# A change to a kernel

A Trainium2 kernel in Tile. Each change is traced through the code before it is run; then its result is given, and at the end why.

## The inputs

From the reference program:

~~~python
D_MODEL = 1024
BATCH = 1
SEQ = 1024
DEPTH = 1
DEC_BATCH = 1
DEC_SEQ = 64
PAST_LEN = 128
CHUNK = 64
N_GROUPS = 4
D_MIX = D_MODEL
GROUP_W = D_MIX // N_GROUPS
CONV_W = 31
DN_HEADS = 4
DN_HEAD_DIM = GROUP_W // DN_HEADS
DN_CONV = 4
POOL_WINDOWS = (2, 4, 8, 16)
POOL_GROUP = GROUP_W // 4
POOL_PREFIX = 15
SB_HEADS = 4
SB_HEAD_DIM = GROUP_W // SB_HEADS
SB_BLOCK = 128
SB_NEG = -1e30
D_FF = ((8 * D_MODEL // 3 + 255) // 256) * 256
N_MOD = 6
EPS = 1e-6
IN_CONV = 2 * GROUP_W
IN_DN_QKV = 3 * GROUP_W
IN_DN_GATE = GROUP_W
IN_DN_A = DN_HEADS
IN_DN_B = DN_HEADS
IN_POOL = GROUP_W
IN_SB = 3 * GROUP_W
D_IN = IN_CONV + IN_DN_QKV + IN_DN_GATE + IN_DN_A + IN_DN_B + IN_POOL + IN_SB
kernel_name = 'hybrid_streaming_encoder_step'
~~~

The reference program's inputs, by name, type and shape:

~~~text
x_prompt: float32 [1, 1024, 1024]
x_sample: float32 [1, 64, 1024]
c_prompt: float32 [1, 1024]
c_sample: float32 [1, 1024]
cache_conv: float32 [1, 1, 30, 256]
state_dn: float32 [1, 1, 4, 64, 64]
cache_dn_conv: float32 [1, 1, 3, 768]
cache_pool: float32 [1, 1, 15, 256]
cache_sb_k: float32 [1, 1, 4, 128, 64]
cache_sb_v: float32 [1, 1, 4, 128, 64]
w_ada: float32 [1, 1024, 6144]
b_ada: float32 [1, 6144]
norm_mix: float32 [1, 1024]
norm_ffn: float32 [1, 1024]
w_in: float32 [1, 1024, 2568]
w_out: float32 [1, 1024, 1024]
conv_dw_w: float32 [1, 31, 256]
conv_dw_b: float32 [1, 256]
conv_ln_g: float32 [1, 256]
conv_ln_b: float32 [1, 256]
dn_conv_w: float32 [1, 4, 768]
dn_a_log: float32 [1, 4]
dn_dt_bias: float32 [1, 4]
dn_norm_g: float32 [1, 64]
pool_w: float32 [1, 4, 64, 64]
pool_scale: float32 [1, 256]
sb_q_norm: float32 [1, 64]
sb_k_norm: float32 [1, 64]
ffn_w_gate: float32 [1, 1024, 2816]
ffn_w_up: float32 [1, 1024, 2816]
ffn_w_down: float32 [1, 2816, 1024]
~~~

## The kernel

This version passes the check below. Parts that the changes do not touch are left out, as marked.

~~~python
from contextlib import ExitStack
import concourse.bass as bass
import concourse.tile as tile
from concourse import mybir
from concourse._compat import with_exitstack
F32 = mybir.dt.float32
F32R = mybir.dt.float32r
I32 = mybir.dt.int32
ACTF = mybir.ActivationFunctionType
ALU = mybir.AluOpType
AX = mybir.AxisListType
PSUM = bass.MemoryType.PSUM
DRAM = bass.MemoryType.DRAM
EPS = 1e-6
NEG = -1e30
NCH = 4
LOOK = 1
LAG = 1
STB = 4
SILU_T = 14
DEFER = 2
SHIFT_DVE = (3, 6)
ADA_N = 1
ADA_B = 2
WIDE = 6
KT = 8
FT = 22
FCH = 2
SAMP_DN = 515
SAMP_CV = 542
SAMP_PL = 527
CONST_COLS = {}
VEC_COLS = {}
def _layout(table, items):
    o = 0
    for name, w in items:
        table[name] = (o, w)
        o += w
    return o
N_CONST = _layout(CONST_COLS, [
# ... lines 41 to 44 left out
N_VEC = _layout(VEC_COLS, [
# ... lines 46 to 48 left out
@with_exitstack
def hybrid_encoder_kernel(ctx: ExitStack, tc: tile.TileContext, io):
    nc = tc.nc
    P = 128
    class Half:
        pass
    HA, HB = Half(), Half()
    HA.name, HA.n, HA.chunks, HA.segs = "A", 512, [(0, 512)], [(0, 512, 0)]
    HB.name, HB.n, HB.chunks, HB.segs = "B", 576, [(0, 288), (288, 288)], [(0, 512, 0), (512, 64, 1)]
    HA.x, HB.x = io["xa"], io["xb"]
    HA.y, HB.y = io["ya"], io["yb"]
    HA.tt, HB.tt = [0, 128, 256, 384], [0, 128, 256, 384, 448]
    HA.row0, HB.row0 = 0, 512
    HA.samp, HB.samp = False, True
    const = ctx.enter_context(tc.tile_pool(name="const", bufs=1))
    xp = ctx.enter_context(tc.tile_pool(name="xp", bufs=1))
    act = ctx.enter_context(tc.tile_pool(name="act", bufs=1))
    gp = ctx.enter_context(tc.tile_pool(name="gp", bufs=1))
    wp = ctx.enter_context(tc.tile_pool(name="wp", bufs=2))
    st = ctx.enter_context(tc.tile_pool(name="st", bufs=STB))
    tp = ctx.enter_context(tc.tile_pool(name="tp", bufs=5))
    fp = ctx.enter_context(tc.tile_pool(name="fp", bufs=1))
    sb = ctx.enter_context(tc.tile_pool(name="sb", bufs=1))
    dn = ctx.enter_context(tc.tile_pool(name="dn", bufs=1))
    sm = ctx.enter_context(tc.tile_pool(name="sm", bufs=4))
    ps_mm = ctx.enter_context(tc.tile_pool(name="ps_mm", bufs=2, space=PSUM))
    ps_dn = ctx.enter_context(tc.tile_pool(name="ps_dn", bufs=2, space=PSUM))
    ps_cv = ctx.enter_context(tc.tile_pool(name="ps_cv", bufs=1, space=PSUM))
    ps_sb = ctx.enter_context(tc.tile_pool(name="ps_sb", bufs=1, space=PSUM))
    dr = ctx.enter_context(tc.tile_pool(name="dr", bufs=1, space=DRAM))
    def ST(name):
        return st.tile([P, 576], F32, tag="st", name=name)
    def TT(name):
        return tp.tile([P, 636], F32, tag="t", name=name)
    def SS(name):
        return sb.tile([P, 512], F32, tag="s", name=name, bufs=1)
    def PC(name):
        return ps_cv.tile([P, 512], F32, tag="cv", name=name)
    def PD(name):
        return ps_dn.tile([P, 512], F32, tag="dn", name=name)
    def PZ(name):
        return ps_sb.tile([P, 512], F32, tag="z", name=name)
    nc.scalar.preload_act_table_set("natural_log_exp_and_others")
    def act_(out, in_, func, bias=0.0, scale=1.0):
        nc.scalar.activation(out, in_, func, bias=bias, scale=scale)
    def copy_a(out, in_):
        nc.scalar.activation(out, in_, ACTF.Copy)
    def copy_v(out, in_):
        nc.vector.tensor_copy(out=out, in_=in_)
    def tt(out, a, b, op):
        nc.vector.tensor_tensor(out=out, in0=a, in1=b, op=op)
    def stt(out, a, s, b, op0, op1):
        nc.vector.scalar_tensor_tensor(out, a, s, b, op0, op1)
    def ts(out, a, s1, s2, op0, op1=None):
        if op1 is None:
            nc.vector.tensor_scalar(out, a, s1, None, op0)
        else:
            nc.vector.tensor_scalar(out, a, s1, s2, op0, op1)
    def vabs(out, a):
        nc.vector.tensor_scalar(out.bitcast(I32), a.bitcast(I32), 0x7FFFFFFF, None, ALU.bitwise_and)
    def mm(out, lhsT, rhs, start=True, stop=True):
        return nc.tensor.matmul(out, lhsT=lhsT, rhs=rhs, start=start, stop=stop)
    def mms(out, lhsT, rhs, start=True, stop=True):
        nc.tensor.matmul(out, lhsT=lhsT, rhs=rhs, start=start, stop=stop, skip_group_check=True)
    def f(ap):
        return ap.bitcast(F32)
    c2 = const.tile([P, KT, 2], F32, name="c2")
    nc.sync.dma_start(out=c2, in_=io["c2"])
    cst = const.tile([P, N_CONST], F32, name="cst")
    vec = const.tile([P, N_VEC], F32, name="vec")
    def C(name):
        o, w = CONST_COLS[name]
        return cst[:, o:o + w]
    def V(name, i=None, n=1):
        o, w = VEC_COLS[name]
        if i is None:
            return vec[:, o:o + w]
        return vec[:, o + i:o + i + n]
    epst = const.tile([P, 1], F32, name="epst")
    nc.vector.memset(epst, EPS)
    def load_x(h, spare=False):
        h.xt = []
        for k in range(KT):
            if not spare:
                t = xp.tile([P, 576], F32, tag=f"x{k}", name=f"x{h.name}{k}")
            elif k < 5:
                t = TT("xs")
            elif k < 7:
                t = fp.tile([P, 636], F32, tag=f"cy{k - 5}", name="xs")
            else:
                t = dn.tile([P, 576], F32, tag="f0", name="xs")
            (nc.sync.dma_start if h.samp else load)(out=t[:, 0:h.n], in_=h.x[:, k])
            h.xt.append(t)
    def sigmoid_chain(e, a):
        vabs(e, a)
        act_(e, e, ACTF.Exp, scale=-1.0)
        act_(e, e, ACTF.Ln, bias=1.0)
        stt(e, a, 0.0, e, ALU.min, ALU.subtract)
        act_(e, e, ACTF.Exp)
    mod = const.tile([P, 48, 2], F32, name="mod")
    s1 = const.tile([P, KT, 2], F32, name="s1")
    s2 = const.tile([P, KT, 2], F32, name="s2")
    cbt = []
    def ada_setup():
        t = sm.tile([P, KT, 2], F32, tag="c2t", name="c2t", bufs=1)
        sigmoid_chain(t, c2)
        tt(c2, c2, t, ALU.mult)
        cb = [sb.tile([P, 1024], F32, tag=f"cb{g}", name=f"cb{g}") for g in range(2)]
        for g in range(2):
            for x in range(2):
# ... lines 159 to 161 left out
                pb = PD("pcb")
                mm(pb, C("ones"), d)
                copy_a(cb[g][:, 512 * x:512 * x + 512], pb)
            cbt.append(cb[g])
    def ada_dve(w, col, groups):
        for g in groups:
            junk = sb.tile([P, 1024], mybir.dt.bfloat16, tag="pl", name="junk")
            nc.vector.tensor_tensor_reduce(out=junk, in0=w, in1=cbt[g], scale=1.0, scalar=V("b_ada", col),
                                           op0=ALU.mult, op1=ALU.add, accum_out=mod[:, col, g:g + 1])
    def load(out, in_):
        tc.keep_in_program_order(nc.sync.dma_start(out=out, in_=in_))
    def ada_pair(k, pm):
        if k % 3 < 2:
            wv = sb.tile([P, 1024], F32, tag=("k2", "q2")[k % 3], name="wadv")
        else:
            wv = dn.tile([P, 1560], F32, tag="raw", name="wadv")[:, 0:1024]
        load(wv, io["wada"][8 + k])
        if k % 4 < 2 or k in SHIFT_DVE:
            t = gp.tile([P, 1152], F32, tag=f"g{k % 2}", name="wadp")
            load(t[:, 0:1024], io["wada"][k])
            w = [t[:, 0:512], t[:, 512:1024]]
        else:
            w = []
            for x, tag in enumerate((("W", "X"), ("qd", "nl"))[k % 2]):
                t = dn.tile([P, 576], F32, tag=tag, name="wadp")[:, 0:512]
                load(t, io["wada"][k, :, 512 * x:512 * x + 512])
                w.append(t)
        ada_dve(wv, 8 + k, (0, 1))
        ts(s1[:, k], mod[:, 8 + k], 1.0, V("norm_mix", k), ALU.add, ALU.mult)
        if k in SHIFT_DVE:
            ada_dve(t[:, 0:1024], k, (0, 1))
        else:
            for j in range(KT):
                mm(pm[:, 2 * k:2 * k + 2], w[j // 4][:, j % 4 * 128:(j % 4 + 1) * 128], c2[:, j], j == 0, j == KT - 1)
            tt(mod[:, k], pm[:, 2 * k:2 * k + 2], V("b_ada", k).to_broadcast([P, 2]), ALU.add)
    ada_left = list(range(32))
    def ada_step(n=1):
        for _ in range(min(n, len(ada_left))):
            j = ada_left.pop(0)
            t = gp.tile([P, 1152], F32, tag=f"g{j % 2}", name="wadt")
            with behind():
                nc.sync.dma_start(out=t[:, 0:1024], in_=io["wadat"][j])
            ada_dve(t[:, 0:1024], 16 + j, (0,))
    def ada_sample():
        for j in range(32):
            t = sb.tile([P, 1024], F32, tag=("k2", "q2")[j % 2], name="wads")
            nc.sync.dma_start(out=t, in_=io["wadat"][j])
            ada_dve(t, 16 + j, (1,))
        scale2(1)
    def scale2(g):
        ts(s2[:, :, g], mod[:, 32:40, g], 1.0, None, ALU.add)
        tt(s2[:, :, g], s2[:, :, g], V("norm_ffn"), ALU.mult)
    def rstd_of(h, acc, early):
        pns = []
        for c0, n in h.chunks:
            pn = (PD if pns else PC)("pn") if early else gemm_bank("pn")
            mm(pn[:, 0:n], C("ones"), acc[:, c0:c0 + n])
            pns.append((pn, c0, n))
        for pn, c0, n in pns:
            act_(acc[:, c0:c0 + n], pn[:, 0:n], ACTF.Ln, bias=epst, scale=1.0 / 1024)
        act_(acc[:, 0:h.n], acc[:, 0:h.n], ACTF.Exp, scale=-0.5)
        return acc
    def sumsq(h, acc, k, tag=None):
        c = slice(0, h.n)
        if k == 0:
            act_(acc[:, c], h.xt[k][:, c], ACTF.Square)
        else:
            q = ST("sq") if tag is None else TT("sq") if tag == "t" else act.tile([P, 576], F32, tag=tag, name="sq")
            act_(q[:, c], h.xt[k][:, c], ACTF.Square)
            tt(acc[:, c], acc[:, c], q[:, c], ALU.add)
    def new_acc(early=False):
        if early:
            return fp.tile([P, 636], F32, tag="cy0", name="acc")
        return fp.tile([P, 576], F32, tag="rstd", name="acc")
    def split(h, src, hi, lo):
        n = h.n
        copy_a(hi[:, 0:n], src[:, 0:n])
        tt(lo[:, 0:n], src[:, 0:n], f(hi[:, 0:n]), ALU.subtract)
    def modulate_k(h, k, r, sc, shift0, in_place):
        t = h.xt[k] if in_place else ST("nrm")
        h.hi.append(act.tile([P, 576], F32R, tag=f"hi{k}", name=f"hi{k}"))
        h.lo.append(act.tile([P, 576], F32R, tag=f"lo{k}", name=f"lo{k}"))
        for s0, w, g in h.segs:
            c = slice(s0, s0 + w)
            sh = mod[:, shift0 + k, g:g + 1]
            stt(t[:, c], h.xt[k][:, c], sc[:, k, g:g + 1], r[:, c], ALU.mult, ALU.mult)
            act_(h.hi[k][:, c], t[:, c], ACTF.Identity, bias=sh)
            stt(h.lo[k][:, c], t[:, c], sh, f(h.hi[k][:, c]), ALU.add, ALU.subtract)
    def modulate(h, acc, sc, shift0, in_place=False):
        r = rstd_of(h, acc, in_place)
        h.hi, h.lo = [], []
        for k in range(KT):
            modulate_k(h, k, r, sc, shift0, in_place)
    w_last = [None]
    def behind():
        return tc.issue_after(w_last[0])
    def load_w(src, cols, pin=False):
        with tc.high_priority():
            raw = wp.tile([P, 1056], F32, tag="wraw", name="wraw")
            i = nc.sync.dma_start(out=raw[:, 0:cols], in_=src)
            w_last[0] = i.ins
            if pin:
                tc.keep_in_program_order(i)
            hi = wp.tile([P, 1056], F32R, tag="whi", name="whi")
            lo = wp.tile([P, 1056], F32R, tag="wlo", name="wlo")
            copy_a(hi[:, 0:cols], raw[:, 0:cols])
            tt(lo[:, 0:cols], raw[:, 0:cols], f(hi[:, 0:cols]), ALU.subtract)
        return hi, lo
    wide = [False]
    turn = [0]
    BANKS = [(ps_mm, "mm"), (ps_mm, "mm"), (ps_dn, "dn"), (ps_dn, "dn"), (ps_cv, "cv"), (ps_sb, "z"), (ps_sb, "c"), (ps_sb, "o")]
    def gemm_bank(name="pg"):
        turn[0] += 1
        pool, tag = BANKS[turn[0] % 8] if wide[0] else BANKS[0]
        return pool.tile([P, 512], F32, tag=tag, name=name)
    def gemm_fm(h, src, xh, xl, order, w=None, o=0):
        nk = len(order)
        wh, wl = w or load_w(src, nk * 128)
        out = []
        for c0, n in h.chunks:
            ps = gemm_bank()
            for i, k in enumerate(order):
                a, b = wh[:, o + k * 128:o + (k + 1) * 128], wl[:, o + k * 128:o + (k + 1) * 128]
                mm(ps[:, 0:n], a, xh[k][:, c0:c0 + n], i == 0, False)
                mm(ps[:, 0:n], a, xl[k][:, c0:c0 + n], False, False)
                mm(ps[:, 0:n], b, xh[k][:, c0:c0 + n], False, i == nk - 1)
            out.append((ps, c0, n))
        return out
    KALL = list(range(KT))
    mixd = {"A": dr.tile([KT, P, 512], F32, name="mixA"), "B": dr.tile([KT, P, 576], F32, name="mixB")}
    u_r = const.tile([P, P], F32R, name="u_r")
    omu_r = const.tile([P, P], F32R, name="omu_r")
    id_r = const.tile([P, P], F32R, name="id_r")
    neg_r = const.tile([P, P], F32R, name="neg_r")
    gqk = const.tile([P, 2], F32, name="gqk")
    abt = {}
    sbd = {"vf": dr.tile([4, P, 4, 64], F32, name="svf")}
    def sb_v(h, t, ps):
        samp = h.tt[t] == 448
        vf = ST("vf")
        copy_a(vf[:, 0:264], ps[:, 0:264])
        lo = 64 if samp else 0
        r0 = 1024 if samp else h.row0 + h.tt[t]
# ... lines 305 to 308 left out
        vs = ST("vs")
        copy_a(vs[:, 0:256].bitcast(F32R), vf[:, 0:256])
        tt(vs[:, 256:512].bitcast(F32R), vf[:, 0:256], vs[:, 0:256], ALU.subtract)
        for x in range(2):
            nc.sync.dma_start(out=sbd["v", h.name][:, :, t, x].rearrange("h p c -> p h c"),
                              in_=vs[:, 256 * x:256 * x + 256].rearrange("p (h d) -> p h d", d=64))
    ud = {}
    def sb_setup(h):
        ntt = len(h.tt)
        abt[h.name] = const.tile([P, 5, 8], F32, name=f"abt{h.name}")
        sbd["q", h.name] = dr.tile([256, 2, h.n], F32, name=f"sq{h.name}")
        sbd["k", h.name] = dr.tile([4, P, h.n], F32, name=f"sk{h.name}")
        sbd["v", h.name] = dr.tile([4, P, ntt, 2, 64], F32, name=f"sv{h.name}")
    def sb_qk(h):
        n_ = h.n
        for pi, piece in enumerate(("k", "q")):
            for m in range(2):
# ... lines 326 to 329 left out
                with tc.high_priority():
                    for ps, c0, n in tiles:
                        copy_a(t[:, c0:c0 + n], ps[:, 0:n])
                        act_(sq[:, c0:c0 + n], ps[:, 0:n], ACTF.Square)
                    for c0, n in h.chunks:
                        pn = PC("pqk")
                        mm(pn[:, 0:n], C("bdones"), sq[:, c0:c0 + n])
                        act_(sq[:, c0:c0 + n], pn[:, 0:n], ACTF.Ln, bias=epst, scale=1.0 / 64)
                    act_(sq[:, 0:n_], sq[:, 0:n_], ACTF.Exp, scale=-0.5)
                    stt(t[:, 0:n_], t[:, 0:n_], gqk[:, pi:pi + 1], sq[:, 0:n_], ALU.mult, ALU.mult)
                    copy_a(sq[:, 0:n_].bitcast(F32R), t[:, 0:n_])
                    d = sbd[piece, h.name]
                    if piece == "k":
                        nc.sync.dma_start(out=io["sbk"][m, :, h.row0:h.row0 + n_], in_=t[:, 0:n_])
                    tt(lo[:, 0:n_].bitcast(F32R), t[:, 0:n_], sq[:, 0:n_], ALU.subtract)
                    for x, v in enumerate((sq, lo)):
                        if piece == "k":
                            for y in range(2):
                                nc.sync.dma_start(out=d[2 * m + y, 64 * x:64 * x + 64], in_=v[64 * y:64 * y + 64, 0:n_])
                        else:
                            nc.sync.dma_start(out=d[128 * m:128 * m + 128, x], in_=v[:, 0:n_])
    def sb_vab(h):
        ntt = len(h.tt)
        w2 = [load_w(io["wsv"][kh], 1056) for kh in range(2)]
        rounds = [[0, 1], [2, 3]] + ([[4]] if h.samp else [])
        for rd in rounds:
            banks = [ps_mm.tile([P, 512], F32, tag="mm", name="pv") for _ in rd]
            for kh in range(2):
                wh, wl = w2[kh]
                for ps, t in zip(banks, rd):
                    for k4 in range(4):
                        k = kh * 4 + k4
                        tok = slice(h.tt[t], h.tt[t] + 128)
                        o = ps[:, 0:264]
                        a, b = wh[:, k4 * 264:(k4 + 1) * 264], wl[:, k4 * 264:(k4 + 1) * 264]
                        mm(o, h.hi[k][:, tok], a, kh == 0 and k4 == 0, False)
                        mm(o, h.lo[k][:, tok], a, False, False)
                        mm(o, h.hi[k][:, tok], b, False, kh == 1 and k4 == 3)
            with tc.high_priority():
                for ps, t in zip(banks, rd):
                    sb_v(h, t, ps)
    def sb_block(rows, wid, zmm, psC, psO, kpart, first, last, avs, rounded=True):
        z = PZ("z")
        zmm(z)
        zs = sb.tile([P, 512], F32, tag="zs", name="zs", bufs=3)
        e = sb.tile([P, 512], F32, tag="e", name="e")
        r = slice(rows, 128)
        copy_a(zs[r, 0:wid], z[r, 0:wid])
        vabs(e[r, 0:wid], zs[r, 0:wid])
        act_(e[r, 0:wid], e[r, 0:wid], ACTF.Exp, scale=-1.0)
        act_(e[r, 0:wid], e[r, 0:wid], ACTF.Ln, bias=1.0)
        stt(e[r, 0:wid], zs[r, 0:wid], 0.0, e[r, 0:wid], ALU.max, ALU.add)
        sh = sb.tile([P, 512], F32R, tag="sh", name="sh")
        sl = sb.tile([P, 512], F32R, tag="sl", name="sl")
        copy_a(sh[r, 0:wid], e[r, 0:wid])
        tt(sl[r, 0:wid], e[r, 0:wid], f(sh[r, 0:wid]), ALU.subtract)
        o = 512 - wid if psC is not None and kpart else 0
        mms(psC[:, o:o + wid], u_r[r], sh[r, 0:wid], first, False)
        mms(psC[:, o:o + wid], u_r[r], sl[r, 0:wid], False, False)
        tt(zs[r, 0:wid], zs[r, 0:wid], psC[r, o:o + wid], ALU.subtract)
        act_(zs[r, 0:wid], zs[r, 0:wid], ACTF.Exp)
        if not last:
            mms(psC[:, o:o + wid], omu_r[r], sh[r, 0:wid], False, False)
            mms(psC[:, o:o + wid], omu_r[r], sl[r, 0:wid], False, False)
        if not rounded:
            for i, (v, out, c0) in enumerate(avs):
                n = out.shape[-1]
                mms(out, v, zs[r, c0:c0 + n], first and i == 0, last)
            return
        ph = sb.tile([P, 512], F32R, tag="ph", name="ph")
        copy_a(ph[r, 0:wid], zs[r, 0:wid])
        pl = sb.tile([P, 512], F32R, tag="pl", name="pl")
        tt(pl[r, 0:wid], zs[r, 0:wid], f(ph[r, 0:wid]), ALU.subtract)
        for i, (v, out, c0) in enumerate(avs):
            n = out.shape[-1]
            mms(out, v, ph[r, c0:c0 + n], first and i == 0, False)
            mms(out, v, pl[r, c0:c0 + n], False, last)
    def sb_finish(h, hd, psO, c0, n, dst0):
        o = SS("sbo")
        r0 = 64 * (hd % 2)
        if h.samp:
            copy_a(o[64:128, 0:n], psO[64:128, c0:c0 + n])
            tt(o[0:64, 0:n], psO[0:64, c0:c0 + n], o[64:128, 0:n], ALU.add)
        else:
            copy_a(o[0:64, 0:n], psO[0:64, c0:c0 + n])
        nc.sync.dma_start(out=mixd[h.name][6 + hd // 2, r0:r0 + 64, dst0:dst0 + n], in_=o[0:64, 0:n])
    def sb_attn(h):
        nb = 4 if h.name == "A" else 8
        for hd in range(4):
            k2 = sb.tile([P, 8, P], F32R, tag="k2", name="k2")
            v2 = sb.tile([P, 8, 128], F32R if h.samp else F32, tag="v2", name="v2")
            q2 = sb.tile([P, 2, 512], F32R, tag="q2", name="q2")
            for b0 in range(0, nb, 4):
                src = "A" if b0 == 0 else "B"
                nc.gpsimd.dma_start(out=k2[:, b0:b0 + 4].rearrange("p b c -> p (b c)"), in_=sbd["k", src][hd, :, 0:512])
                if h.samp:
                    nc.gpsimd.dma_start(out=v2[:, b0:b0 + 4], in_=sbd["v", src][hd, :, 0:4].rearrange("p t x d -> p t (x d)"))
                else:
                    nc.sync.dma_start(out=v2[:, 0:4, 0:64], in_=sbd["vf"][hd])
            for y in range(2):
                nc.gpsimd.dma_start(out=q2[64 * y:64 * y + 64], in_=sbd["q", h.name][64 * hd:64 * hd + 64, :, 0:512])
            psC = ps_sb.tile([P, 512], F32, tag="c", name="psC")
            psO = ps_sb.tile([P, 512], F32, tag="o", name="psO")
            for b in reversed(range(nb)):
                c0 = max(0, (b - (nb - 4)) * 128)
                wid = 512 - c0
                dg = b >= nb - 4
                def zmm(z, b=b, c0=c0, wid=wid, dg=dg):
                    mms(z[:, 0:wid], k2[:, b], q2[:, 0, c0:512], True, False)
                    mms(z[:, 0:wid], k2[:, b], q2[:, 1, c0:512], False, not dg)
                    if dg:
                        mms(z[:, 0:128], id_r, neg_r, False, True)
                sb_block(0, wid, zmm, psC, psO, True, b == nb - 1, b == 0, [(v2[:, b] if h.samp else v2[:, b, 0:64], psO[:, c0:512] if h.samp else psO[0:64, c0:512], 0)], h.samp)
            sb_finish(h, hd, psO, 0, 512, 0)
    def sb_sample():
# ... lines 445 to 447 left out
        k2 = sb.tile([P, 8, P], F32R, tag="k2", name="k2s")
        v2 = sb.tile([P, 8, 128], F32R, tag="v2", name="v2s")
        q2 = sb.tile([P, 2, 4, P], F32R, tag="q2", name="q2s")
        kv = k2[:, 0:4].rearrange("p a c -> p (a c)")
        tmp = sb.tile([P, 512], F32R, tag="sh", name="ktmp")
        copy_a(kv[0:64], kp[0:64, 0:512])
        copy_a(tmp[64:128], kp[64:128, 0:512])
        tt(kv[64:128], kp[64:128, 0:512], f(tmp[64:128]), ALU.subtract)
        vp = SS("vp")[:, 0:256].rearrange("p (h d) -> p h d", d=64)
        nc.sync.dma_start(out=vp, in_=io["vp"])
        copy_a(v2[:, 0:4, 0:64], vp)
        tt(v2[:, 0:4, 64:128], vp, f(v2[:, 0:4, 0:64]), ALU.subtract)
        nc.gpsimd.dma_start(out=k2[:, 4:8], in_=sbd["k", "B"][:, :, 448:576].rearrange("h p c -> p h c"))
        nc.gpsimd.dma_start(out=v2[:, 4:8], in_=sbd["v", "B"][:, :, 4].rearrange("h p x d -> p h (x d)"))
# ... lines 462 to 465 left out
        psC = ps_sb.tile([P, 512], F32, tag="c", name="psCs")
        psO = ps_sb.tile([P, 512], F32, tag="o", name="psOs")
        for new in (True, False):
            off, rows = (4, 64) if new else (0, 0)
            def zmm(z, off=off, new=new):
                for hd in range(4):
                    for a in range(2):
                        mms(z[:, hd * 64:hd * 64 + 64], k2[:, off + hd], q2[:, a, hd, 64:128], hd == 0 and a == 0, not new and a == 1)
                    if new:
                        mms(z[:, hd * 64:hd * 64 + 64], id_r, neg_r[:, 64:128], False, True)
            r = slice(rows, 128)
            sb_block(rows, 256, zmm, psC, psO, False, new, not new,
                     [(v2[r, off + hd], psO[:, hd * 64:hd * 64 + 64], hd * 64) for hd in range(4)])
        for hd in range(4):
            sb_finish(HB, hd, psO, hd * 64, 64, 512)
    S_p = const.tile([P, 2, 64], F32, name="S_p")
    S_s = const.tile([P, 2, 64], F32, name="S_s")
    def gemm_out(h, kind, n_tiles, w0, skip=0):
        if skip == 0:
            ud[kind, h.name] = dr.tile([n_tiles, P, h.n], F32, name=f"u{kind}{h.name}")
        d = ud[kind, h.name]
        for i in range(skip, n_tiles):
            ada_step(ADA_B if h.samp else ADA_N)
            t = ST("ust")
            for ps, c0, n in gemm_fm(h, io["wfm"][w0 + i], h.hi, h.lo, KALL):
                with tc.high_priority():
                    copy_a(t[:, c0:c0 + n], ps[:, 0:n])
            with tc.high_priority():
                nc.sync.dma_start(out=d[i], in_=t[:, 0:h.n])
    def dn_feats(h, tok0, n):
        samp = tok0 == 512 and h.samp
        raw = dn.tile([P, 6, 260], F32, tag="raw", name="raw")
        u = ud["dn", h.name]
        if samp:
            nc.sync.dma_start(out=raw[:, :, 0:3], in_=io["dncs"])
        elif tok0 == 0 and not h.samp:
            nc.vector.memset(raw[:, :, 0:3], 0.0)
        if tok0 == 0 or samp:
            if tok0 == 0 and h.samp:
                nc.sync.dma_start(out=raw[:, :, 0:3], in_=ud["dn", "A"][0:6, :, 509:512].rearrange("i p c -> p i c"))
            nc.sync.dma_start(out=raw[:, :, 3:3 + n], in_=u[0:6, :, tok0:tok0 + n].rearrange("i p c -> p i c"))
        else:
# ... lines 508 to 513 left out
        for x in range(3):
            o = dn.tile([P, 576], F32, tag=f"f{x}", name=f"dnf{x}")[:, 0:512].rearrange("p (a c) -> p a c", a=2)
            e = dn.tile([P, 2, 256], F32, tag="fe", name="dne", bufs=2)
            for y in range(2):
                i = 2 * x + y
                ts(o[:, y, 0:n], raw[:, i, 0:n], V("dw", 4 * i), None, ALU.mult)
                for j in range(1, 4):
                    stt(o[:, y, 0:n], raw[:, i, j:j + n], V("dw", 4 * i + j), o[:, y, 0:n], ALU.mult, ALU.add)
            oo, ee = o[:, :, 0:n], e[:, :, 0:n]
            sigmoid_chain(ee, oo)
            tt(oo, oo, ee, ALU.mult)
            if x < 2:
                act_(ee, oo, ACTF.Square)
                pn = PD("pl2")
                p3 = pn[:, 0:2 * n].rearrange("p (a c) -> p a c", a=2)
                mm(p3, C("bdones"), ee)
                act_(ee, p3, ACTF.Ln, bias=epst)
                act_(ee, ee, ACTF.Exp, scale=-0.5)
                if x == 0:
                    stt(oo, oo, 0.125, ee, ALU.mult, ALU.mult)
                else:
                    tt(oo, oo, ee, ALU.mult)
            feats.append(o)
        g = dn.tile([P, 2, 256], F32, tag="gate", name="gate")
        e = dn.tile([P, 2, 256], F32, tag="fe", name="ge", bufs=2)
        gg, ee = g[:, :, 0:n], e[:, :, 0:n]
        nc.sync.dma_start(out=gg, in_=u[6:8, :, tok0:tok0 + n].rearrange("i p c -> p i c"))
        sigmoid_chain(ee, gg)
        stt(gg, gg, V("ng"), ee, ALU.mult, ALU.mult)
        return feats, g
    def dn_decays(h):
        NC = 9 if h.samp else 8
        ab = abt[h.name]
        v = dn.tile([P, 2, 2, 9], F32, tag="abv", name="abv")
        nt = 5 if h.samp else 4
        for par in range(2):
            n_t = nt if par == 1 else 4
            pe = ps_dn.tile([P, 512], F32, tag="dn", name="psel")
            rp = slice(64 * par, 64 * par + 64)
            mm(pe[:, 0:8 * n_t], C("sel2")[rp], ab[rp, 0:n_t].rearrange("p t c -> p (t c)"))
            src = pe[:, 0:8 * n_t].rearrange("p (t a q b) -> p a q t b", a=2, q=2, b=2)
            for hp in range(2):
# ... lines 556 to 560 left out
        vv = v[:, :, :, 0:NC]
        tt(vv[:, 0], vv[:, 0], V("dtb").unsqueeze(2).to_broadcast([P, 2, NC]), ALU.add)
        l = dn.tile([P, 2, 2, 9], F32, tag="abl", name="abl")
        ll = l[:, :, :, 0:NC]
        vabs(ll, vv)
        act_(ll, ll, ACTF.Exp, scale=-1.0)
        act_(ll, ll, ACTF.Ln, bias=1.0)
        D = {}
        for nm in ("g", "lnb", "gc", "kd", "gl", "beg", "beta"):
            D[nm] = dn.tile([P, 2, 9], F32, tag=f"c_{nm}", name=f"c_{nm}")[:, :, 0:NC]
        ea = sm.tile([P, 2], F32, tag="ea", name="ea", bufs=1)
        act_(ea, V("alog"), ACTF.Exp)
        stt(D["g"], vv[:, 0], 0.0, ll[:, 0], ALU.max, ALU.add)
        stt(D["g"], D["g"], -1.0, ea.unsqueeze(2).to_broadcast([P, 2, NC]), ALU.mult, ALU.mult)
        stt(D["lnb"], vv[:, 1], 0.0, ll[:, 1], ALU.min, ALU.subtract)
        pg = ps_dn.tile([P, 512], F32, tag="dn", name="pgc")
        mm(pg[:, 0:2 * NC], C("bdu"), D["g"])
        mm(pg[:, 64:64 + 2 * NC], C("bdones"), D["g"])
        copy_v(D["gc"], pg[:, 0:2 * NC].rearrange("p (a c) -> p a c", a=2))
        tot = pg[:, 64:64 + 2 * NC].rearrange("p (a c) -> p a c", a=2)
        tt(D["kd"], tot, D["gc"], ALU.subtract)
        act_(D["kd"], D["kd"], ACTF.Exp)
        act_(D["gl"], tot, ACTF.Exp)
        act_(D["beta"], D["lnb"], ACTF.Exp)
        tt(D["lnb"], D["gc"], D["lnb"], ALU.add)
        act_(D["beg"], D["lnb"], ACTF.Exp)
        D["gcl"] = D["lnb"]
        return D
    nld, xd = {}, {}
    for key, nx in ((False, 2 * NCH), (True, 2)):
        nld[key] = dr.tile([4, 16, 2, nx, 4, 16], F32, name=f"nld{nx}")
        xd[key] = dr.tile([4, 16, 2, nx, 4, 16], F32, name=f"xd{nx}")
    def dn_zero():
        z = TT("zero")
        nc.vector.memset(z[:, 0:128 * NCH], 0.0)
        for key, nx in ((False, 2 * NCH), (True, 2)):
            for hp in range(2):
                nc.sync.dma_start(out=xd[key][:, :, hp].rearrange("b i x c j -> (b i) (x c j)"), in_=z[0:64, 0:64 * nx])
    def dn_group(h, feats, gate, D, ch0, nch, tok0, mtok0, S):
# ... lines 600 to 602 left out
        def T4(tag, bufs=1):
            return dn.tile([P, 576], F32, tag=tag, name=tag)[:, 0:128 * NCH]
        def v4(t):
            return t[:, 0:w].rearrange("p (a c d) -> p a c d", a=2, c=nch)
        def v3(t):
            return t[:, 0:w].rearrange("p (x d) -> p x d", d=64)
        def bc(x):
            return x[:, :, ch0:ch0 + nch].unsqueeze(3).to_broadcast(sh4)
        def cb(x):
            return x.unsqueeze(1).to_broadcast([P, 2 * nch, 64])
        def PS(name):
            return PD(name)
        def ftok(i, pair, c):
            return feats[i // 2][:, pair, tok0 + 64 * c:tok0 + 64 * c + 64]
        def batch(out, lhs, rhs):
            for pair in range(2):
                for c in range(nch):
                    j = (pair * nch + c) * 64
                    for hp in range(2):
                        r = slice(64 * hp, 64 * hp + 64)
                        mm(out[r, j:j + 64], lhs(pair, c, j)[r], rhs(pair, c, j)[r])
        def flip(out, lhs):
            for pair in range(2):
                for c in range(nch):
                    j = (pair * nch + c) * 64
                    for hp in range(2):
                        r = slice(64 * hp, 64 * hp + 64)
                        if hp == 0:
                            nc.tensor.transpose(out[r, j:j + 64], lhs(pair, c, j)[r], C("sel2")[r, 0:64])
                        else:
                            mm(out[r, j:j + 64], lhs(pair, c, j)[r], C("sel2")[r, 0:64])
# ... lines 634 to 637 left out
        pg = PS("pgcb")
        mm(pg[:, 0:w], C("bdones"), gu[:, 0:w])
        tmp = T4("X")
        tt(v4(tmp), v4(pg), bc(D["gc"]), ALU.subtract)
        qd = T4("qd")
        act_(qd[:, 0:w], pg[:, 0:w], ACTF.Exp)
# ... lines 644 to 646 left out
        dm = T4("W")
        tt(v4(dm), bc(D["gcl"]), v4(pg), ALU.subtract)
        tt(v3(dm), v3(dm), cb(C("addl")), ALU.add)
        act_(dm[:, 0:w], dm[:, 0:w], ACTF.Exp)
        tt(v3(tmp), v3(tmp), cb(C("addc")), ALU.add)
        act_(tmp[:, 0:w], tmp[:, 0:w], ACTF.Exp)
        pk = PS("pkk")
        batch(pk, ft(2), ft(2))
        nl = T4("nl")
        stt(nl[:, 0:w], pk[:, 0:w], -1.0, dm[:, 0:w], ALU.mult, ALU.mult)
        pq = PS("pkq")
        batch(pq, ft(2), ft(0))
        at = T4("at")
# ... lines 660 to 669 left out
        X, Y, W = T4("X"), T4("Y"), T4("W")
        def mt(i):
            o = CONST_COLS["mt"][0] + 64 * (i - 4)
            return cb(cst[:, o:o + 64])
# ... lines 674 to 677 left out
        N = dn.tile([64, 256], F32, tag="fsn", name="fsn")[0:8 * nx]
        T = dn.tile([64, 256], F32, tag="fst", name="fst")[0:8 * nx]
        tmp = dn.tile([64, 64], F32, tag="fsu", name="fsu")[0:8 * nx]
# ... lines 681 to 684 left out
        copy_v(T, N)
        ts(T[:, 0:256:17], T[:, 0:256:17], 1.0, None, ALU.add)
        for k in range(1, 15):
            n = 15 - k
            u3 = tmp[:, 0:n * k].rearrange("p (i j) -> p i j", j=k)
            tt(u3, N3[:, k + 1:16, k:k + 1].to_broadcast([8 * nx, n, k]), T3[:, k:k + 1, 0:k].to_broadcast([8 * nx, n, k]), ALU.mult)
            tt(T3[:, k + 1:16, 0:k], T3[:, k + 1:16, 0:k], u3, ALU.add)
        for q in range(4):
            nc.sync.dma_start(out=ins[q, :, :, :, q].rearrange("i h x j -> (h x) i j"),
# ... lines 694 to 697 left out
        flip(pw, blk(X))
        copy_a(Y[:, 0:w], pw[:, 0:w])
        for lev in range(4, 6):
            pw = PS("pw")
# ... lines 702 to 705 left out
            if lev < 5:
                px = PS("px")
                batch(px, blk(W), blk(X))
                tt(X[:, 0:w], X[:, 0:w], px[:, 0:w], ALU.add)
            tt(Y[:, 0:w], Y[:, 0:w], py[:, 0:w], ALU.add)
        pu = PS("pu")
        batch(pu, blk(Y), blk(vb))
        u = T4("nl")
        copy_a(u[:, 0:w], pu[:, 0:w])
        pwt = PS("pwt")
        batch(pwt, blk(kbe), blk(Y))
        wT = T4("X")
        copy_a(wT[:, 0:w], pwt[:, 0:w])
        po = ps_dn.tile([P, 512], F32, tag="dn", name="po")
        u4, o4 = v4(u), v4(po)
        for c in range(nch):
            pv2 = PS("pvn")
            for pair in range(2):
                j = (pair * nch + c) * 64
                for hp in range(2):
                    r = slice(64 * hp, 64 * hp + 64)
                    mm(pv2[r, pair * 64:pair * 64 + 64], wT[r, j:j + 64], S[r, pair])
                    mms(po[r, j:j + 64], qd[r, j:j + 64], S[r, pair], c == 0 and pair == 0, False)
            vn = dn.tile([P, 2, 64], F32, tag="vn", name="vn", bufs=2)
            tt(vn, u4[:, :, c], pv2[:, 0:128].rearrange("p (a d) -> p a d", a=2), ALU.subtract)
            for pair in range(2):
                act_(S[:, pair], S[:, pair], ACTF.Copy, scale=D["gl"][:, pair, ch0 + c:ch0 + c + 1])
            pk2 = PS("pkv")
            for pair in range(2):
                j = (pair * nch + c) * 64
                for hp in range(2):
                    r = slice(64 * hp, 64 * hp + 64)
                    mm(pk2[r, pair * 64:pair * 64 + 64], kup[r, j:j + 64], vn[r, pair])
                    mms(po[r, j:j + 64], at[r, j:j + 64], vn[r, pair], False, True)
            tt(S, S, pk2[:, 0:128].rearrange("p (a d) -> p a d", a=2), ALU.add)
        sq = T4("Y")
        act_(sq[:, 0:w], po[:, 0:w], ACTF.Square)
        ss = sm.tile([P, 2, 4], F32, tag="oss", name="oss")
        nc.vector.tensor_reduce(out=ss[:, :, 0:nch], in_=v4(sq), axis=AX.X, op=ALU.add)
        act_(ss[:, :, 0:nch], ss[:, :, 0:nch], ACTF.Ln, bias=epst, scale=1.0 / 64)
        act_(ss[:, :, 0:nch], ss[:, :, 0:nch], ACTF.Exp, scale=-0.5)
# ... lines 747 to 753 left out
    def delta(h):
        D = dn_decays(h)
        for b in range(2):
            feats, gate = dn_feats(h, 256 * b, 256)
            for g in range(4 // NCH):
                dn_group(h, feats, gate, D, 4 * b + NCH * g, NCH, 64 * NCH * g, 256 * b + 64 * NCH * g, S_p)
        if h.samp:
            feats, gate = dn_feats(h, 512, 64)
            dn_group(h, feats, gate, D, 8, 1, 0, 512, S_s)
            nc.sync.dma_start(out=io["dn_s"], in_=S_s)
            nc.sync.dma_start(out=io["dn_p"], in_=S_p)
    cvcar = const.tile([P, 2, 30], F32, name="cvcar")
    def conv(h):
        wn = SAMP_CV + 64 if h.samp else 512
        ys = []
        for i in range(2):
            g, e, buf = TT("cvg"), TT("cve"), TT("cvb")
            u = ud["cv", h.name]
            nc.sync.dma_start(out=g[:, 0:h.n], in_=u[2 * i + 1])
            nc.sync.dma_start(out=buf[:, 30:542], in_=u[2 * i, :, 0:512])
# ... lines 774 to 787 left out
            y = fp.tile([P, 636], F32, tag=f"cy{i}", name=f"cy{i}")
            ts(y[:, 0:wn], buf[:, 0:wn], V("cw", 31 * i), V("cb", i), ALU.mult, ALU.add)
            for j in range(1, 31):
                stt(y[:, 0:wn], buf[:, j:j + wn], V("cw", 31 * i + j), y[:, 0:wn], ALU.mult, ALU.add)
            ys.append(y)
        hn = (wn + 1) // 2
        for c0 in range(0, wn, hn):
            n = min(hn, wn - c0)
            pm = PC("pmu")
            for i in range(2):
                mm(pm[:, 0:n], C("ones"), ys[i][:, c0:c0 + n], i == 0, i == 1)
            for i in range(2):
                stt(ys[i][:, c0:c0 + n], pm[:, 0:n], -1.0 / 256, ys[i][:, c0:c0 + n], ALU.mult, ALU.add)
        r = TT("cvr")
        sq = []
# ... lines 803 to 806 left out
        for c0 in range(0, wn, hn):
            n = min(hn, wn - c0)
            pm = PC("pvar")
            for i in range(2):
                mm(pm[:, 0:n], C("ones"), sq[i][:, c0:c0 + n], i == 0, i == 1)
            act_(r[:, c0:c0 + n], pm[:, 0:n], ACTF.Ln, bias=epst, scale=1.0 / 256)
        act_(r[:, 0:wn], r[:, 0:wn], ACTF.Exp, scale=-0.5)
        for i in range(2):
            y = ys[i]
            e = TT("cvz")
            tt(y[:, 0:wn], y[:, 0:wn], r[:, 0:wn], ALU.mult)
            ts(y[:, 0:wn], y[:, 0:wn], V("lng", i), V("lnb", i), ALU.mult, ALU.add)
            sigmoid_chain(e[:, 0:wn], y[:, 0:wn])
            tt(e[:, 0:wn], y[:, 0:wn], e[:, 0:wn], ALU.mult)
            nc.sync.dma_start(out=mixd[h.name][i, :, 0:512], in_=e[:, 0:512])
            if h.samp:
                nc.sync.dma_start(out=mixd[h.name][i, :, 512:576], in_=e[:, 542:606])
    def load_wk0(k):
        if k % 3 < 2:
            wh, wl = load_w(io["wk0"][k], 768, True)
            return [wh, wh[:, 384:768]], [wl, wl[:, 384:768]]
        raw = wp.tile([P, 1056], F32, tag="wraw", name="wraw")
        load(raw[:, 0:768], io["wk0"][k])
        wh, wl = [], []
        for x in range(2):
            a, b = TT("whi"), TT("wlo")
            c = slice(384 * x, 384 * x + 384)
            copy_a(a[:, 0:384].bitcast(F32R), raw[:, c])
            tt(b[:, 0:384].bitcast(F32R), raw[:, c], a[:, 0:384], ALU.subtract)
            wh.append(a.bitcast(F32R))
            wl.append(b.bitcast(F32R))
        return wh, wl
    def start(h):
        acc = new_acc()
        for k in range(KT):
            sumsq(h, acc, k, f"lo{k}")
        r = rstd_of(h, acc, True)
        h.hi, h.lo = [], []
        pm = ps_sb.tile([P, 512], F32, tag="o", name="pmod")
        banks = [p.tile([P, 512], F32, tag=t, name="pk")
                 for p, t in ((ps_mm, "mm"), (ps_mm, "mm"), (ps_dn, "dn"), (ps_dn, "dn"), (ps_sb, "z"), (ps_sb, "c"))]
        ws = []
        def prep(k):
            if k < KT:
                ada_pair(k, pm)
            if 0 <= k - LAG < KT:
                ws.append(load_wk0(k - LAG))
        for k in range(LOOK + LAG):
            prep(k)
        for k in range(KT):
            prep(k + LOOK + LAG)
            wh, wl = ws[k]
            modulate_k(h, k, r, s1, 0, True)
            for m, ps in enumerate(banks):
                c = slice(m % 3 * 128, m % 3 * 128 + 128)
                a, b = wh[m // 3][:, c], wl[m // 3][:, c]
                mm(ps, a, h.hi[k][:, 0:512], k == 0, False)
                mm(ps, a, h.lo[k][:, 0:512], False, False)
                mm(ps, b, h.hi[k][:, 0:512], False, k == KT - 1)
        d = ud["dn", h.name] = dr.tile([8, P, h.n], F32, name=f"udn{h.name}")
        for m, ps in enumerate(banks):
            t = ST("ust")
            copy_a(t[:, 0:512], ps)
            nc.sync.dma_start(out=d[m], in_=t[:, 0:512])
    plw = const.tile([P, 2, P], F32, name="plw")
    def pool(h):
        nb = 606 if h.samp else 527
        wn = SAMP_PL + 64 if h.samp else 512
        for i in range(2):
# ... lines 876 to 888 left out
            for lev in range(1 if i == 0 else 3):
                s = TT("pls")
                tt(s[:, 0:ln - step], cur[:, 0:ln - step], cur[:, step:ln], ALU.add)
                cur, ln, step = s, ln - step, step * 2
            last = TT("pll")
            tt(last[64:128, 0:ln - step], cur[64:128, 0:ln - step], cur[64:128, step:ln], ALU.add)
            o = TT("plo")
            for rr, win, wd in ((slice(0, 64), cur, 2 if i == 0 else 8), (slice(64, 128), last, 4 if i == 0 else 16)):
                off = 16 - wd
                stt(o[rr, 0:wn], win[rr, off:off + wn], C("invw")[rr, i:i + 1], buf[rr, 15:15 + wn], ALU.mult, ALU.subtract)
                if not h.samp:
                    tt(o[rr, 0:16], win[rr, off:off + 16], C("inv16")[rr, 16 * i:16 * i + 16], ALU.mult)
                    tt(o[rr, 0:16], o[rr, 0:16], buf[rr, 15:31], ALU.subtract)
            for c0, n, d0 in [(0, 512, 0)] + ([(SAMP_PL, 64, 512)] if h.samp else []):
                pp = PC("ppl")
                mm(pp[:, 0:n], plw[:, i], o[:, c0:c0 + n])
                m = TT("plm")
                act_(m[:, 0:n], pp[:, 0:n], ACTF.Copy, scale=V("pscale", i))
                nc.sync.dma_start(out=mixd[h.name][4 + i, :, d0:d0 + n], in_=m[:, 0:n])
    def mix_tiles():
        t = [dn.tile([P, 576], F32R, tag=tag, name="mixs") for tag in ("W", "X", "Y", "nl", "at", "kbe", "kup", "vb", "qd")]
        raw = dn.tile([P, 1560], F32R, tag="raw", name="mixs")
        t += [raw[:, 0:576], raw[:, 576:1152]]
        t += [sb.tile([P, 1024], F32R, tag=tag, name="mixs") for tag in ("k2", "q2", "v2", "cb0", "cb1")]
        return t
    def residual(h, m, col, ps, c0, n):
        for s0, w, g in h.segs:
            a, b = max(s0, c0), min(s0 + w, c0 + n)
            if a < b:
                stt(h.xt[m][:, a:b], ps[:, a - c0:b - c0], mod[:, col + m, g:g + 1], h.xt[m][:, a:b], ALU.mult, ALU.add)
    def out_proj(h):
        hi, lo = [None] * KT, [None] * KT
        order = [6, 7, 4, 5, 0, 1, 2, 3]
        with tc.high_priority():
            spare = mix_tiles() if h.samp else None
            for i, k in enumerate(order):
                if h.samp:
                    t = dn.tile([P, 576], F32, tag=f"f{1 + i % 2}", name="mixt")
                    hi[k], lo[k] = spare[2 * i], spare[2 * i + 1]
                else:
                    t = ST("mixt")
                    hi[k] = act.tile([P, 576], F32R, tag=f"hi{k}", name=f"hi{k}")
                    lo[k] = act.tile([P, 576], F32R, tag=f"lo{k}", name=f"lo{k}")
# ... lines 932 to 943 left out
    def ffn(h):
# ... lines 945 to 947 left out
        def gate(t):
            silu = h.samp or t >= SILU_T
            a = ST("fa")
            for ps, c0, n in gemm_fm(h, io["wgate"][t], h.hi, h.lo, KALL):
                with tc.high_priority():
                    if not silu:
                        copy_a(a[:, c0:c0 + n], ps[:, 0:n])
                    else:
                        act_(a[:, c0:c0 + n], ps[:, 0:n], ACTF.Silu)
# ... lines 957 to 962 left out
        def up(t, a):
            j = t % FCH
            for ps, c0, n in gemm_fm(h, io["wup"][t], h.hi, h.lo, KALL):
                with tc.high_priority():
                    tt(a[:, c0:c0 + n], a[:, c0:c0 + n], ps[:, 0:n], ALU.mult)
            with tc.high_priority():
                tg = gp.tile([P, 1152], F32R, tag=f"g{j}", name=f"g{j}")
                th, tl = tg[:, 0:576], tg[:, 576:1152]
                copy_a(th[:, 0:n_], a[:, 0:n_])
                tt(tl[:, 0:n_], a[:, 0:n_], f(th[:, 0:n_]), ALU.subtract)
            return th, tl
        def down(c, g, ms=range(KT)):
            mw = 8 // FCH
            for m in ms:
                if m % mw == 0:
                    w = load_w(io["wdown"][c, m // mw], 1024)
                o = (m % mw) * FCH * 128
                for ps, c0, n in gemm_fm(h, None, [t[0] for t in g], [t[1] for t in g], list(range(FCH)), w, o):
                    with tc.high_priority():
                        residual(h, m, 40, ps, c0, n)
                if c == FT // FCH - 1:
                    nc.sync.dma_start(out=h.y[:, m], in_=h.xt[m][:, 0:n_])
# ... lines 985 to 1016 left out
    def norm1(h):
        with tc.high_priority():
            acc = new_acc(True)
            for k in range(KT):
                sumsq(h, acc, k, "t")
            modulate(h, acc, s1, 0, True)
    def in_proj(h):
        sb_setup(h)
        sb_vab(h)
        gemm_out(h, "dn", 8, 0, 0 if h.samp else 6)
        sb_qk(h)
        gemm_out(h, "cv", 4, 8)
        gemm_out(h, "pl", 2, 12)
    def mixers(h):
        delta(h)
        sb_attn(h)
        if h.samp:
            sb_sample()
            ada_sample()
        conv(h)
        pool(h)
# ... lines 1038 to 1050 left out
_IN_SHAPES = [
# ... lines 1052 to 1058 left out
_OUT_SHAPES = [
# ... lines 1060 to 1076 left out
    def mtr(s):
        k, i = pm[:, None], j[None, :]
        return (i // (2 * s) == k // (2 * s)) & ((i // s) % 2 == 1) & ((k // s) % 2 == 0)
# ... lines 1080 to 1097 left out
def _pack(inputs):
    import numpy as np
    d = {k: np.asarray(v) for k, v in inputs.items()}
    def fm(a):
        return np.ascontiguousarray(a.reshape(-1, 128).T)
    def wt(w):
        k, n = w.shape
        return np.ascontiguousarray(w.reshape(k // 128, 128, n // 128, 128).transpose(2, 1, 0, 3)).reshape(n // 128, 128, k)
# ... lines 1106 to 1119 left out
    def piece(cols):
        n = cols.shape[2]
        return cols.reshape(2, 4, 128, n).transpose(0, 2, 1, 3).reshape(2, 128, 4 * n)
# ... lines 1123 to 1139 left out
    def cache(t, n):
        return t[0, 0].T.reshape(n, 128, -1).transpose(1, 0, 2)
# ... lines 1142 to 1146 left out
    def hp(v):
        return np.repeat(v.reshape(2, 2).T, 64, axis=0)
    parts = [
# ... lines 1150 to 1153 left out
        fm(d["pool_scale"][0]), np.tile(d["dn_norm_g"][0], 2).reshape(128, 1),
        hp(d["dn_dt_bias"][0]), hp(d["dn_a_log"][0]),
        np.stack([np.tile(d["sb_k_norm"][0], 2), np.tile(d["sb_q_norm"][0], 2)], 1),
# ... lines 1157 to 1168 left out
    def cache(t):
        return np.ascontiguousarray(t.transpose(2, 1, 0).reshape(1, 1, t.shape[2], -1))
    def state(t):
        return np.ascontiguousarray(t.transpose(1, 0, 2).reshape(1, 1, 4, 64, 64))
    def heads(t):
        return np.ascontiguousarray(t.reshape(1, 1, -1, 4, 64).transpose(0, 1, 3, 2, 4))
# ... lines 1175 to 1180 left out
def build(nc):
    io = {}
    for n, s in _IN_SHAPES:
        io[n] = nc.dram_tensor(f"in_{n}_dram", s, F32, kind="ExternalInput").ap()
    for n, s in _OUT_SHAPES:
        io[n] = nc.dram_tensor(f"out_{n}_dram", s, F32, kind="ExternalOutput").ap()
    with tile.TileContext(nc, schedule_with_timeline_sim=True) as tc:
        hybrid_encoder_kernel(tc, io)
def kernel(**inputs):
    import concourse.bacc as _bacc
    from concourse.bass_utils import run_bass_kernel_spmd as _run
    nc = _bacc.Bacc("TRN2", target_bir_lowering=False, num_devices=1)
    build(nc)
    r = _run(nc, [_pack(inputs)], core_ids=[0])
    return _unpack({n: r.results[0][f"out_{n}_dram"] for n, _ in _OUT_SHAPES})
~~~

## The check

Each version is built for the chip and then run in the instruction-level simulator with its race detector on. The run must end, and the outputs must be finite and agree with the reference within bounds. A version can fail by a data race, a semaphore race, a deadlock, NaN or inf, wrong values, a read of memory that it has not written, or a refusal by the build. The simulator fills memory that was never written with NaN and refuses most reads of bytes that still belong to an earlier tile. Tile gives a tile its slot at its first write; tiles of one tag take their slots in the order in which the code first writes them, while other ready work may be reordered; a deadlock over slots is found when the kernel is built.

## Change 1, to the kernel above

~~~diff
--- before.py
+++ after.py
@@ -73,7 +73,7 @@
     sm = ctx.enter_context(tc.tile_pool(name="sm", bufs=4))
     ps_mm = ctx.enter_context(tc.tile_pool(name="ps_mm", bufs=2, space=PSUM))
     ps_dn = ctx.enter_context(tc.tile_pool(name="ps_dn", bufs=2, space=PSUM))
-    ps_cv = ctx.enter_context(tc.tile_pool(name="ps_cv", bufs=1, space=PSUM))
+    ps_cv = ctx.enter_context(tc.tile_pool(name="ps_cv", bufs=2, space=PSUM))
     ps_sb = ctx.enter_context(tc.tile_pool(name="ps_sb", bufs=1, space=PSUM))
     dr = ctx.enter_context(tc.tile_pool(name="dr", bufs=1, space=DRAM))
     def ST(name):
@@ -83,11 +83,11 @@
     def SS(name):
         return sb.tile([P, 512], F32, tag="s", name=name, bufs=1)
     def PC(name):
-        return ps_cv.tile([P, 512], F32, tag="cv", name=name)
+        return ps_cv.tile([P, 512], F32, tag="z", name=name)
     def PD(name):
         return ps_dn.tile([P, 512], F32, tag="dn", name=name)
     def PZ(name):
-        return ps_sb.tile([P, 512], F32, tag="z", name=name)
+        return ps_cv.tile([P, 512], F32, tag="z", name=name)
     nc.scalar.preload_act_table_set("natural_log_exp_and_others")
     def act_(out, in_, func, bias=0.0, scale=1.0):
         nc.scalar.activation(out, in_, func, bias=bias, scale=scale)
@@ -269,7 +269,7 @@
         return hi, lo
     wide = [False]
     turn = [0]
-    BANKS = [(ps_mm, "mm"), (ps_mm, "mm"), (ps_dn, "dn"), (ps_dn, "dn"), (ps_cv, "cv"), (ps_sb, "z"), (ps_sb, "c"), (ps_sb, "o")]
+    BANKS = [(ps_mm, "mm"), (ps_mm, "mm"), (ps_dn, "dn"), (ps_dn, "dn"), (ps_cv, "z"), (ps_cv, "z"), (ps_sb, "c"), (ps_sb, "o")]
     def gemm_bank(name="pg"):
         turn[0] += 1
         pool, tag = BANKS[turn[0] % 8] if wide[0] else BANKS[0]
@@ -371,14 +371,14 @@
     def sb_block(rows, wid, zmm, psC, psO, kpart, first, last, avs, rounded=True):
         z = PZ("z")
         zmm(z)
-        zs = sb.tile([P, 512], F32, tag="zs", name="zs", bufs=3)
-        e = sb.tile([P, 512], F32, tag="e", name="e")
+        zs = sb.tile([P, 512], F32, tag="zs", name="zs", bufs=2)
+        e = sb.tile([P, 512], F32, tag="e", name="e", bufs=2)
         r = slice(rows, 128)
-        copy_a(zs[r, 0:wid], z[r, 0:wid])
-        vabs(e[r, 0:wid], zs[r, 0:wid])
+        act_(e[r, 0:wid], z[r, 0:wid], ACTF.Abs)
         act_(e[r, 0:wid], e[r, 0:wid], ACTF.Exp, scale=-1.0)
         act_(e[r, 0:wid], e[r, 0:wid], ACTF.Ln, bias=1.0)
-        stt(e[r, 0:wid], zs[r, 0:wid], 0.0, e[r, 0:wid], ALU.max, ALU.add)
+        copy_a(zs[r, 0:wid], z[r, 0:wid])
+        stt(e[r, 0:wid], z[r, 0:wid], 0.0, e[r, 0:wid], ALU.max, ALU.add)
         sh = sb.tile([P, 512], F32R, tag="sh", name="sh")
         sl = sb.tile([P, 512], F32R, tag="sl", name="sl")
         copy_a(sh[r, 0:wid], e[r, 0:wid])
@@ -844,7 +844,7 @@
         h.hi, h.lo = [], []
         pm = ps_sb.tile([P, 512], F32, tag="o", name="pmod")
         banks = [p.tile([P, 512], F32, tag=t, name="pk")
-                 for p, t in ((ps_mm, "mm"), (ps_mm, "mm"), (ps_dn, "dn"), (ps_dn, "dn"), (ps_sb, "z"), (ps_sb, "c"))]
+                 for p, t in ((ps_mm, "mm"), (ps_mm, "mm"), (ps_dn, "dn"), (ps_dn, "dn"), (ps_cv, "z"), (ps_sb, "c"))]
         ws = []
         def prep(k):
             if k < KT:
~~~

### Trace

1. The diff, hunk by hunk.
 - Pool `ps_cv`: `bufs` goes from 1 to 2.
 - `PC`: pool `ps_cv`, tag `cv` becomes `z`. `PZ`: moves from `ps_sb` tag `z` to `ps_cv` tag `z`.
 - `BANKS` entries 4 and 5 both become `(ps_cv, "z")`.
 - `sb_block`: `zs` goes from 3 slots to 2 and `e` from 1 to 2. `vabs` on `zs` becomes a ScalarE `ACTF.Abs` on PSUM `z`. The copy into `zs` moves after `Ln`. The `stt` reads `z` instead of `zs`.
 - `start`: the fifth `pk` bank is taken from `(ps_cv, "z")`.

2. PSUM space. Before: `mm` 2, `dn` 2, `cv` 1, and `z`, `c`, `o` 1 each, which is 8. After: `mm` 2, `dn` 2, `ps_cv` `z` 2, `c` 1, `o` 1, which is 8. A [128, 512] F32 tile is 2048 bytes per partition, exactly one bank, and there are eight. No printed line still names `(ps_sb, "z")` or tag `cv`: `PC`, `PZ`, `BANKS` and `start` were the four places, and all are rewritten. The memory fits.

3. SBUF space. `zs` and `e` are 512 F32, 2048 bytes per slot. Before: 3 + 1 slots, 8192 bytes. After: 2 + 2 slots, 8192 bytes. Growth is zero. Whether the left-out lines of `sb_sample` (445 to 447, which make `kp`, and 462 to 465) or of `sb_qk` use these tags with another `bufs` cannot be seen.

4. Can the shared tag `z` run out of slots? Live tiles are counted in program order.
 - `start`, half A: `rstd_of(h, acc, True)` has one chunk, so it takes one `PC("pn")`, read by the `Ln`, then free. Then `banks` holds one `z` tile through all eight k trips. Inside the loop, the printed lines of `ada_pair` use `pm` (tag `o`), and `load_wk0` and `modulate_k` use no PSUM. Live: 1, at most 2 with a `pn` not yet drained.
 - `norm1`, half B: chunks (0,288) and (288,288) give `PC` for the first and `PD` for the second. One `z` tile.
 - `sb_qk`: `PC("pqk")` is written by `mm` and read by `Ln` in the same trip. One at a time.
 - `sb_block`: one `PZ`, last read by the `stt`. The next block's `z` takes the other slot, and the third waits for the first block's `stt`.
 - `conv`: `pmu` is read by two `stt`, `pvar` by one `Ln`. `pool`: `ppl` is read by one `act_`.
 Every holder's last reader depends only on earlier code, so no holder waits for a later `z` tile.

5. Wide mode. `turn % 8` gives 0,1 = `mm`, 2,3 = `dn`, 4,5 = `z`, 6 = `c`, 7 = `o`. A half B `gemm_fm` opens two tiles. Turns 4 and 5 take the two `z` slots, and turn 12 reuses the slot of turn 4 after its copy or residual. This is the same rotation depth of eight as before. Parts of `ffn` are left out, but the number of tiles alive between two uses of a bank is unchanged by this edit.

6. Could high priority or `keep_in_program_order` turn the shared tag into a cycle? A `pqk` in `sb_qk` has high priority but takes its `z` slot in code order. The pinned DMAs (`load`, and `load_w` with `pin`) write SBUF tiles and wait on their readers. Those readers include `modulate_k` through `r`, which needs `pn`, first written before any `pk`. All edges run backward in the code. What changes is overlap: `conv`'s `pmu` now comes after `sb_attn`'s `z` tiles. That costs time only.

7. `sb_block`, half A, head 0. First trip: b = 3, c0 = 384, wid = 128, dg true. `zmm` writes `z[:, 0:128]` with `start=True`, accumulates the second product, then adds `id_r` times `neg_r`. `Abs` reads `z[0:128, 0:128]`, all written. Middle trip: b = 1, c0 = 128, wid = 384; the three matmuls cover 384, 384 and 128 columns, and the reads cover 384. Last trip: b = 0, wid = 512, the full bank. Half B with b = 3 has c0 = 0, dg false, wid = 512. Each read lies within the written columns.

8. `sb_sample`: `new` gives rows = 64, wid = 256. The only `start` is hd = 0, a = 0; it clears the bits of the whole bank on the written quadrants, so heads 1 to 3 overwrite at a = 0 and accumulate at a = 1. `k2[:, off + hd]` has 128 columns, so all partitions of `z` are written. The reads are `z[64:128, 0:256]`. The new `Abs` and `stt` take the same range `r` as `e` and `zs`, so no partition shift arises.

9. Does a bank that moves from `z` use to `PC` use carry stale accumulation? With dg, `z` columns past 128 never get `stop=True`. The next user is `mm(..., start=True)`, which clears the bits before writing. The Trainium skill's PSUM page says `last_mm` has no observable effect on hardware, so on the chip an unstopped group leaves nothing behind for a later `first_mm`; here `z` is written only through `mms`, with `skip_group_check=True`.

10. Legality of `act_(e, z, ACTF.Abs)`. ScalarE reads PSUM and writes SBUF. The ScalarE page lists abs among the cheap functions present in every table set, including the preloaded exp and ln set. Bias 0.0 and scale 1.0 leave |z|. The masked entries near -1e30 give 1e30, then `Exp` with scale -1 gives 0, `Ln` with bias 1 gives 0. The results match the removed `vabs` path.

11. Legality of `stt(e, z, 0.0, e, max, add)`. The VectorE inputs are `z` in PSUM and `e` in SBUF: one tensor from PSUM, within the limit. Output `e` is in place at equal indices. The two inputs are not both in SBUF, so the two-quadrant hazard has no case here. The value is max(z, 0) + ln(1 + exp(-|z|)), as before.

12. Bank conflict: `copy_a(zs, z)` on ScalarE and the `stt` on VectorE both read `z`. The `stt` waits for `Ln` through `e`, but nothing in the data orders it against the copy that follows `Ln`. Read against read still collides on hardware. Tile's bank tracker serialises any same-bank pair of two engines within a tensor, reads included, so a semaphore falls between them. The printed `dn_group` relies on the same tracking, with `tt(v4(tmp), v4(pg), ...)` beside `act_(qd, pg, Exp)`. Two live tiles never share a bank.

13. `zs` and `e` reuse. `zs` is first written by the copy. The later `tt(zs, zs, psC)` waits for it through the tile, and `Exp` follows. With two slots, block n+2's copy waits for block n's last reader: `mms(out, v, zs...)` for half A, the `pl` subtraction for half B. Those depend on `psC` work of block n, all earlier. `e` of block n+2 waits for block n's `sl` subtraction. `sh`, `sl`, `ph` and `pl` keep one slot, and their waits are unchanged. No removed operation carried an order that another relied on: the old chain `zs` to `vabs` to `e` is replaced by `z` to `e`, and `zs` keeps its own.

14. Forecast. No fault was found. The riskiest new access is the VectorE read of `z` beside the ScalarE copy from the same bank, closed by Tile's same-bank serialisation within a tensor. The slot question on the merged tag closes with at most two live tiles against `bufs=2`. The remaining doubt lies in the left-out lines that may name `zs` or `e`. The version is expected to pass.

Verdict before the run: it passes the check (chance of passing: 86 in 100).

### Result

The version passed the check.

## Why change 1 passed

A near version was refused by the build:

~~~text
AssertionError: tensor_tensor: in0 and in1 cannot both be in PSUM; an instruction reads at most one non-scalar input from PSUM (copy one to SBUF first)
  line 1031, in mixers: sb_attn(h)
  line 441, in sb_attn: sb_block(0, wid, zmm, psC, psO, True, b == nb - 1, b == 0, [(v2[:, b] if h.samp else v2[:, b, 0:64], psO[:, c0:512] if h.samp else psO[0:64, c0:512], 0)], h.samp)
  line 388, in sb_block: tt(zs[r, 0:wid], z[r, 0:wid], psC[r, o:o + wid], ALU.subtract)
  line 99, in tt: nc.vector.tensor_tensor(out=out, in0=a, in1=b, op=op)
~~~

From that version to this one:

~~~diff
--- before.py
+++ after.py
@@ -378,4 +378,5 @@
         act_(e[r, 0:wid], e[r, 0:wid], ACTF.Exp, scale=-1.0)
         act_(e[r, 0:wid], e[r, 0:wid], ACTF.Ln, bias=1.0)
+        copy_a(zs[r, 0:wid], z[r, 0:wid])
         stt(e[r, 0:wid], z[r, 0:wid], 0.0, e[r, 0:wid], ALU.max, ALU.add)
         sh = sb.tile([P, 512], F32R, tag="sh", name="sh")
@@ -386,5 +387,5 @@
         mms(psC[:, o:o + wid], u_r[r], sh[r, 0:wid], first, False)
         mms(psC[:, o:o + wid], u_r[r], sl[r, 0:wid], False, False)
-        tt(zs[r, 0:wid], z[r, 0:wid], psC[r, o:o + wid], ALU.subtract)
+        tt(zs[r, 0:wid], zs[r, 0:wid], psC[r, o:o + wid], ALU.subtract)
         act_(zs[r, 0:wid], zs[r, 0:wid], ACTF.Exp)
         if not last:
~~~

The easiest break was the second subtraction in `sb_block`. `z` and `psC` are both PSUM tiles, and the change already moves `stt(e[r, 0:wid], z[r, 0:wid], ...)` onto a direct PSUM read. The line that keeps the rest legal is `copy_a(zs[r, 0:wid], z[r, 0:wid])`, because `tt(zs[r, 0:wid], zs[r, 0:wid], psC[r, o:o + wid], ALU.subtract)` then has one SBUF input and one PSUM input. The `stt` likewise has `z` in PSUM and `e` in SBUF.

The near version lacked the copy and passed `z` and `psC` together. The build stopped at that `tt`, reached from `sb_attn`: "in0 and in1 cannot both be in PSUM". The rule comes from the message. The Trainium skill's PSUM page agrees and adds that on the chip the second input would be read as zeros with no error (not run).

The merged tag also holds. The banks add up to 2 + 2 + 2 + 1 + 1 = 8, and the printed users of `z` each drain before needing a third tile. The `copy_a` and the `stt` both read the same bank from two engines. Tile orders a same-bank pair within a tensor, by its own description; the pass is consistent with that and shows nothing about the chip.

The trace in hindsight. The forecast was right. Step 11 carried it, applying the limit of one PSUM tensor input to the `stt`. The near version broke that limit at `tt(zs, z, psC)`. Step 13 quotes "`tt(zs, zs, psC)`" only for its wait and never counts its PSUM inputs, so the site of the near fault was covered only in passing.

The numbers recount: eight banks in step 2, 8192 bytes on both sides in step 3, and the widths 128, 384 and 512 in step 7. 

Steps 3 and 5 left doubts on unprinted lines of `sb_sample`, `sb_qk` and `ffn`. The pass settles that they neither overflow space nor deadlock the build. It leaves the chip's bank collision question in step 12 open.

To carry over. When a change lets VectorE read a matmul result directly from PSUM instead of its SBUF copy, check every later two-input instruction on that value, and confirm that the copy remains wherever the other tensor input is also in PSUM.
